# A change to a kernel

A Trainium2 kernel in Tile. Each change is traced through the code before it is run; then its result is given, and at the end why.

## The inputs

From the reference program:

~~~python
D_MODEL = 1024
BATCH = 1
SEQ = 512
DEPTH = 1
CHUNK = 64
N_META = 16
Q_BLOCK = 128
D_MIX = D_MODEL
FOX_HEADS = 8
FOX_HEAD_DIM = 64
FOX_WIDTH = FOX_HEADS * FOX_HEAD_DIM
HG_HEADS = 4
HG_EXPAND = 128
HG_HEAD_V = (D_MIX - FOX_WIDTH) // HG_HEADS
HG_K = HG_HEADS * HG_EXPAND
HG_V = HG_HEADS * HG_HEAD_V
D_FF = -(-8 * D_MODEL // (3 * 256)) * 256
EPS = 1e-6
MASK_VALUE = -1e30
LOG_F_MIN = -30.0
IN_SIZES = (FOX_WIDTH, FOX_WIDTH, FOX_WIDTH, FOX_HEADS, HG_K, HG_K, HG_V, HG_V)
IN_COLS = sum(IN_SIZES)
DEPTH_2 = 2
GRID_W = 64
CTX_LEN = 256
N_MIXERS = 2
HEAD_DIM = 64
DA_HEADS = D_MODEL // (2 * HEAD_DIM)
NA_HEADS = D_MODEL // HEAD_DIM
NA_WIN_ROWS = 8
NA_WIN_COLS = 16
D_FF_2 = ((8 * D_MODEL + 3 * 256 - 1) // (3 * 256)) * 256
ROPE_THETA = 10000.0
_drawn_inputs = setup_inputs
def setup_inputs(seed=0):
    out = dict(first_inputs(seed))
    for name, value in second_inputs(seed + 1).items():
        if name != "x":
            out[name + "_2"] = value
    return out
def setup_inputs(seed=0):
    import zlib
    import numpy as np
    out = dict(_drawn_inputs(seed))
    spreads = {}
    factors = {'norm_mix_w': 3.626,
     'hgrn_norm_w': 6.253,
     'norm_ffn_w': 4.3,
     'norm_final_w': 2.773,
     'norm_mix_2': 6.58,
     'norm_ffn_2': 3.185,
     'da_lambda_q1_2': 4.394,
     'da_lambda_k1_2': 8.0,
     'da_subln_2': 5.378,
     'na_rpb_2': 56.538,
     'norm_final_2': 8.144}
    for name, (base, spread) in spreads.items():
        noise = np.random.default_rng([zlib.crc32(name.encode()), seed]).standard_normal(out[name].shape)
        drawn = base * np.exp(spread * noise) if base else spread * noise
        out[name] = __import__('jax').numpy.asarray(drawn.astype(out[name].dtype))
    for name, factor in factors.items():
        out[name] = (out[name] * factor).astype(out[name].dtype)
    return out
~~~

## The kernel

This version passes the check below. Parts that the changes do not touch are left out, as marked.

~~~python
from contextlib import ExitStack
import numpy as np
import concourse.bass as bass
import concourse.tile as tile
from concourse import mybir
F32 = mybir.dt.float32
F32R = mybir.dt.float32r
BF16 = mybir.dt.bfloat16
U8 = mybir.dt.uint8
I32 = mybir.dt.int32
AF = mybir.ActivationFunctionType
ALU = mybir.AluOpType
AX = mybir.AxisListType
PSUM = bass.MemoryType.PSUM
DRAM = bass.MemoryType.DRAM
D = 1024
KT = D // 128
T = 512
NT = T // 128
CTX = 256
NM = 16
TM = NM + T
# ... lines 23 to 31 left out
NAK = CTX + 5 * 128
ADA_DELAY = 3000
def f32(ap):
    return ap.bitcast(F32)
class Pool:
    def __init__(self, es, tc, name, bufs, space=None, **tags):
        kw = {} if space is None else {"space": space}
        self.others = {}
        self.p, self.bufs, self.tags = es.enter_context(tc.tile_pool(name=name, bufs=bufs, **kw)), bufs, tags
    def tile(self, shape, dt, tag=None, name=None):
        tag = tag or name
        if tag in self.others:
            return self.others[tag].tile(shape, dt, tag, name)
        return self.p.tile(shape, dt, tag=tag, name=name, bufs=self.tags.get(tag, self.bufs))
class Kern:
    def __init__(self, ctx, tc, a, o):
        self.ctx, self.tc, self.nc, self.a, self.o = ctx, tc, tc.nc, a, o
        self.dmaq = 0
        self.const = Pool(ctx, tc, "const", 1)
        self.dram = Pool(ctx, tc, "dram", 1, DRAM)
# ... lines 52 to 54 left out
        self.ps = Pool(ctx, tc, "ps", 1, PSUM, acc=2)
        self.pss = None
        ctx.callback(lambda: self.pss.close())
        self.tmp = Pool(ctx, tc, "tmp", 4)
# ... lines 59 to 64 left out
        self.ps.others = {t: p for t in tags}
# ... lines 66 to 69 left out
    def mm(self, out, lhsT, rhs, start, stop):
        self.nc.tensor.matmul(out, lhsT, rhs, start=start, stop=stop)
# ... lines 72 to 86 left out
    def split(self, hi, lo, src, scale=None):
        self.nc.scalar.copy(hi, src)
        self.nc.vector.tensor_tensor(out=lo, in0=src, in1=f32(hi), op=ALU.subtract)
# ... lines 90 to 99 left out
    def rstd_rows(self, psp, acc, n, count, ptag="t"):
        nc = self.nc
        nt = -(-n // 128)
        ps = psp.tile([128, 512], F32, tag=ptag, name="ps_ss")
# ... lines 104 to 157 left out
        for c0, c1 in spans:
# ... lines 159 to 175 left out
    def block1_mix(self):
# ... lines 177 to 179 left out
        psp = self.ps
        xh, xl = [self.xtile(f"xh{k}") for k in range(KT)], [self.xtile(f"xl{k}") for k in range(KT)]
        es = ExitStack()
# ... lines 183 to 192 left out
        full, lat = ((0, 264), (264, 528)), ((NM, TM),)
        proj = lambda i, spans: self.proj_c(psp, a["w_in_c"][i], xh, xl, spans)
        tiles = [(NM + 128 * i, 128) for i in range(NT)] + [(0, NM)]
# ... lines 196 to 198 left out
        self.of = [mp.tile([128, T], F32, name=f"of{k}") for k in range(KT)]
        vst = mp.tile([128, NT + 1, FOX_H, 2, 64], F32R, name="vst")
        ffl = mp.tile([128, NT + 1, 8], F32, name="ffl")
        es = ExitStack()
        bp = Pool(es, tc, "h1", 1)
        ring = Pool(es, tc, "h1r", 2)
# ... lines 205 to 222 left out
        for h in range(HG_H):
            lf = bp.tile([128, TM], F32, name=f"hlf{h}")
            k0 = bp.tile([128, TM], F32, name=f"hk{h}")
            for ps, c0, c1 in proj(h, full):
                nc.scalar.activation(out=lf[:, c0:c1], in_=ps, func=AF.Sigmoid)
                nc.scalar.activation(out=k0[:, c0:c1], in_=ps, func=AF.Sigmoid, scale=-1.0)
# ... lines 229 to 231 left out
            hk.append(k0)
            hlf.append(lf)
        def silu(i, scale):
            q = bp.tile([128, T], F32, name=f"hqg{i}")
            for ps, c0, c1 in proj(i, lat):
# ... lines 237 to 241 left out
        for h in range(HG_H):
# ... lines 243 to 245 left out
            b = bp.tile([128, TM], F32, name=f"hb{h}")
            nc.vector.tensor_tensor_scan(out=b, data0=scanm, data1=lf, initial=0.0, op0=ALU.mult, op1=ALU.add)
            hb.append(b)
        hv = bp.tile([128, NT + 1, 512], F32, name="hv")
        for c in range(2):
            for ti, tn, ps in self.proj_t(psp, a["w_in_t"][c], 256, xh, xl, tiles):
                nc.scalar.copy(hv[:tn, ti, 256 * c:256 * c + 256], ps[:tn, :256])
        env = dict(bp=bp, ring=ring, psp=psp, lmask=lmask)
# ... lines 254 to 257 left out
        for c in (1, 0):
            w = 256 + 8 * c
            for ti, tn, ps in self.proj_t(psp, a["w_in_f"] if c else a["w_in_t"][2], w, xh, xl, tiles):
                v = ps[:tn, 0:256].rearrange("p (g e d) -> p g e d", g=2, e=2)
                for e in range(2):
                    dst = vst[:tn, ti, 4 * c + e:4 * c + 4:2]
                    self.split(dst[:, :, e], dst[:, :, 1 - e], v[:, :, e])
                if c:
                    nc.vector.tensor_tensor(out=ffl[:tn, ti], in0=ps[:tn, 256:264], in1=bias_f[:tn], op=ALU.add)
        es.close()
        es = ExitStack()
        bp = Pool(es, tc, "f1", 1)
        ring = Pool(es, tc, "f1r", 2, None, qs=4, ks=4)
# ... lines 271 to 273 left out
        nc.scalar.activation(out=fe, in_=fe, func=AF.Ln, bias=1.0)
        nc.vector.scalar_tensor_tensor(out=ffl, in0=ffl, scalar=0.0, in1=fe, op0=ALU.min, op1=ALU.subtract)
        lfT = bp.tile([8, TM], F32, name="lfT")
        ps = psp.tile([128, 512], F32, tag="acc", name="ps_lf")
        for i in range(NT):
            nc.tensor.transpose(ps[:8, 128 * i:128 * i + 128], ffl[:, i], self.ident)
        nc.scalar.copy(lfT[:, NM:], ps[:8])
        ps = psp.tile([128, 512], F32, tag="acc", name="ps_lfm")
        nc.tensor.transpose(ps[:8, :NM], ffl[:NM, NT], self.ident[:NM, :NM])
        nc.scalar.copy(lfT[:, :NM], ps[:8, :NM])
        one8 = bp.tile([8, TM], F32, name="one8")
        nc.gpsimd.memset(one8, 1.0)
        cT = bp.tile([8, TM], F32, name="cT")
        nc.vector.tensor_tensor_scan(out=cT, data0=one8, data1=lfT, initial=0.0, op0=ALU.mult, op1=ALU.add)
        nc.vector.tensor_scalar(out=cT, in0=cT, scalar1=-8.0, scalar2=None, op0=ALU.mult)
        cD = self.dram.tile([8, TM], F32, name="cD")
# ... lines 290 to 293 left out
        env = dict(ring=ring, psp=psp, proj=proj, vst=vst, cD=cD, causalb=causalb, full=full, lat=lat)
        job = self.fox_proj(0, env)
        for p in range(4):
            self.fox_pair(job, env)
            if p < 3:
                job = self.fox_proj(p + 1, env)
                if p == 2:
                    for k in (4, 5, 6, 7, 0, 1, 2):
                        self.out_split(k)
        self.out_split(3)
        es.close()
        mes.close()
    def fox_proj(self, p, env):
        nc, ring = self.nc, env["ring"]
        qt = ring.tile([128, 2, T], F32R, tag="qt", name="qt")
        kt = ring.tile([128, 2, TM], F32R, tag="kt", name="kt")
        for ps, c0, c1 in env["proj"](12 + 2 * p, env["full"]):
            self.split(kt[:, 0, c0:c1], kt[:, 1, c0:c1], ps)
# ... lines 312 to 333 stand in the diff
            pt = []
            for i in range(NT):
                nk = NM + 128 * (i + 1)
                off = NM * i + 64 * i * (i + 1)
                pi = pts[:, off:off + nk]
                pt.append(pi)
                cuts = (0, nk) if nk <= 512 else (0, 264, nk)
                mx = self.small.tile([128, 2], F32, tag="fmx", name="fmx")
# ... lines 342 to 350 stand in the diff
                                                   scalar=-3.0e38, op0=ALU.add, op1=ALU.max, accum_out=mx[:, j:j + 1])
                st = self.small.tile([128, 3], F32, tag="fst", name="fst")
                if len(cuts) == 3:
                    nc.vector.tensor_tensor(out=mx[:, 0:1], in0=mx[:, 0:1], in1=mx[:, 1:2], op=ALU.max)
                nc.vector.tensor_scalar(out=st[:, 0:1], in0=mx[:, 0:1], scalar1=-0.125, scalar2=None, op0=ALU.mult)
                nc.scalar.activation(out=pi, in_=pi, func=AF.Exp, scale=0.125, bias=st[:, 0:1], accum_out=st[:, 1:2])
                nc.vector.reciprocal(out=st[:, 2:3], in_=st[:, 1:2])
                nc.vector.tensor_scalar(out=pi, in0=pi, scalar1=st[:, 2:3], scalar2=None, op0=ALU.mult)
            po = psp.tile([128, 512], F32, tag="o", name="ps_o")
            for j in [NT] + list(range(NT)):
                r, c0, i0 = (NM, 0, 0) if j == NT else (128, NM + 128 * j, j)
                tp = psp.tile([128, 512], F32, tag="t", name="ps_t")
                for i in range(i0, NT):
                    nc.tensor.transpose(tp[:r, 128 * i:128 * i + 128], pt[i][:, c0:c0 + r], self.ident)
                ph = ring.tile([128, T], F32R, tag="ph", name="ph")
                pl = ring.tile([128, T], F32R, tag="pl", name="pl")
                s = slice(128 * i0, T)
                self.split(ph[:r, s], pl[:r, s], tp[:r, s])
                v = env["vst"][:r, j, h].rearrange("p u d -> p (u d)")
                self.mm(po[:, s], v, ph[:r, s], j == NT, False)
                self.mm(po[:, s], v, pl[:r, s], False, j == NT - 1)
            m, x = slice(64 * e, 64 * e + 64), slice(64 - 64 * e, 128 - 64 * e)
            nc.scalar.copy(oT[m], po[x])
            nc.vector.tensor_tensor(out=oT[m], in0=oT[m], in1=po[m], op=ALU.add)
    def out_split(self, k):
        self.mh[k], self.ml[k] = self.xtile(f"mh{k}", T), self.xtile(f"ml{k}", T)
        self.split(self.mh[k], self.ml[k], self.of[k])
    def hgrn_head(self, h, env, q, k, b, lf, hv, gate):
        nc = self.nc
        ring, psp, bp = env["ring"], env["psp"], env["bp"]
        vs = slice(128 * h, 128 * h + 128)
        blk = lambda t: t[:, NM:].rearrange("p (n t) -> p n t", t=128)
        bB, qB, kB = blk(b), q.rearrange("p (n t) -> p n t", t=128), blk(k)
        at = ring.tile([128, NT, 128], F32, tag="at", name="at")
        nc.gpsimd.memset(at, 0.0)
        off = 0
        for m in LEVELS:
# ... lines 388 to 401 left out
            for n in range(NT):
                self.mm(ps[:, 64 * n:64 * n + 64], kf[:, 128 * n:128 * n + 128], qf[:, 64 * n:64 * n + 64], True, True)
# ... lines 404 to 419 left out
        ps = psp.tile([128, 512], F32, tag="s", name="ps_a2")
        for n in range(NT):
            fl = lambda t: t[:, n].rearrange("p s u -> p (s u)")
            self.mm(ps[:, 128 * n:128 * n + 128], fl(ke), fl(qe), True, True)
        nc.vector.copy_predicated(out=at, mask=env["lmask"][:, off:off + 128][:, None, :].broadcast_to([128, NT, 128]),
                                  data=ps.rearrange("p (n t) -> p n t", t=128))
        kd = ring.tile([128, TM], F32, tag="kd", name="kd")
# ... lines 427 to 441 left out
        nc.scalar.copy(ktk[:, :384], tp[:, :384])
        nc.scalar.copy(ktk[:NM, 384:], tp[:NM, 384:])
        su = psp.tile([128, 512], F32, tag="t", name="ps_su")
        self.mm(su[:, 384:512], ktk[:NM, 384:512], hv[:NM, NT, vs], True, True)
        for n in range(NT - 1):
            self.mm(su[:, 128 * n:128 * n + 128], ktk[:, 128 * n:128 * n + 128], hv[:, n, vs], True, True)
        st = ring.tile([128, NT, 128], F32, tag="st", name="st")
# ... lines 449 to 457 left out
        oh = self.of[4 + h]
# ... lines 459 to 482 left out
        for part, kt in enumerate(FPARTS):
# ... lines 484 to 518 left out
    def block1_ffn(self):
        nc, a, tc = self.nc, self.a, self.tc
        es = ExitStack()
        psp = self.ps
# ... lines 523 to 534 left out
    def block_seam(self, psp, s):
# ... lines 536 to 539 left out
        for k in range(KT):
# ... lines 541 to 544 left out
            else:
                new = self.tmp.tile([128, T], F32, tag="t", name="sqa2")
                nc.vector.tensor_tensor(out=new, in0=acc2, in1=sq, op=ALU.add)
                acc2 = new
        ps = psp.tile([128, 512], F32, tag="t", name="ps_ss")
        for i in range(NT):
            self.mm(ps[:, i:i + 1], acc[:, 128 * i:128 * i + 128], self.ones[:, 0:1], True, True)
            self.mm(ps[:, 4 + i:5 + i], acc2[:, 128 * i:128 * i + 128], self.ones[:, 0:1], True, True)
# ... lines 553 to 561 left out
        for q in (1, 0):
            for i in range(NT):
                self.mm(pb[q][:, 128 * i:128 * i + 128], r[:, q, i:i + 1].broadcast_to([128, 128]), self.ident, True, True)
# ... lines 565 to 570 left out
        for k in range(KT):
            t = self.tmp.tile([128, T], F32, tag="t", name="nt")
            nc.vector.tensor_tensor(out=perm(t), in0=nat(s["h"][k]), in1=nat(pb[1]), op=ALU.mult)
            xh, xl = self.xtile(f"lh{k}", T), self.xtile(f"ll{k}", T)
            nc.scalar.activation(out=xh, in_=t, func=AF.Identity, scale=wl[:, k:k + 1], bias=sh[:, k:k + 1])
            nc.vector.tensor_scalar(out=t, in0=t, scalar1=wl[:, k:k + 1], scalar2=sh[:, k:k + 1], op0=ALU.mult, op1=ALU.add)
            nc.vector.tensor_tensor(out=xl, in0=t, in1=f32(xh), op=ALU.subtract)
            self.x0h.append(xh)
            self.x0l.append(xl)
        self.h2d = self.dram.tile([KT, 128, T], F32, name="h2d")
        for k in range(KT):
            t = self.tmp.tile([128, T], F32, tag="t", name="h2")
# ... lines 583 to 595 left out
    def ada_job(self, es):
        nc, a = self.nc, self.a
        pool = Pool(es, self.tc, "ada", 1, None, adaw=3)
        conds = []
        for i in range(2):
# ... lines 601 to 603 left out
            conds.append(t)
# ... lines 605 to 619 left out
    def layer0(self):
        nc, a, tc = self.nc, self.a, self.tc
        lat = dict(n=T, tags=("acc", "s"), xh=self.x0h, xl=self.x0l, gate=self.mod(0, 0, 2))
        ctx = dict(n=CTX, tags=("acc", "s"), gate=self.mod(0, 1, 2))
        self.cxp = Pool(self.ctx, tc, "cxn", 16)
        es = ExitStack()
        psp = self.ps
        bp = Pool(es, tc, "l0", 1)
        ces = ExitStack()
        cx = Pool(ces, tc, "l0c", 1)
        ctx["h"] = [cx.tile([128, CTX], F32, name=f"c{k}") for k in range(KT)]
        for k in range(KT):
            nc.sync.dma_start(ctx["h"][k], a["ctxT"][:, k])
        self.norm_x(psp, ctx, self.amod(0, 1, 1, 24), self.mod(0, 1, 0))
        ces.close()
# ... lines 635 to 638 left out
        nc.vector.tensor_reduce(out=ls[:, 0:2], in_=lj, axis=AX.X, op=ALU.add)
        nc.scalar.activation(out=ls[:, 0:2], in_=ls[:, 0:2], func=AF.Exp)
        nlam = bp.tile([128, 1], F32, name="nlam")
        nc.vector.tensor_tensor(out=nlam, in0=ls[:, 1:2], in1=ls[:, 0:1], op=ALU.subtract)
        nc.vector.tensor_scalar(out=nlam, in0=nlam, scalar1=-LAM_INIT, scalar2=None, op0=ALU.add)
# ... lines 644 to 650 stand in the diff
        od = self.dram.tile([6, 128, CTX + T], F32, name="od")
        def out_split(h, o):
            for st, c0 in ((ctx, 0), (lat, CTX)):
                n = st["n"]
                st["oh"][h], st["ol"][h] = self.xtile(f"oh{h}", n), self.xtile(f"ol{h}", n)
                if o is None:
                    t = self.tmp.tile([128, n], F32, tag="t", name="od")
                    nc.sync.dma_start(t, od[h, :, c0:c0 + n])
                else:
                    t = o[:, c0:c0 + n]
                self.split(st["oh"][h], st["ol"][h], t)
        hd = self.da_proj(0, env)
        for h in range(8):
            o, st = self.da_head(hd, env)
            if h < 7:
                hd = self.da_proj(h + 1, env)
            if h == 7:
                for k in range(6):
                    out_split(k, None)
                out_split(6, o6)
            self.da_norm(o, st, env)
            if h < 6:
                nc.sync.dma_start(od[h], o)
            elif h == 6:
                o6 = o
            else:
                out_split(7, o)
        es.close()
        self.scores_psum(s=3, t=2)
        es = ExitStack()
        psp = self.ps
        hl = Pool(es, tc, "hl", 1)
        hp = Pool(es, tc, "l0f", 10, None, g512=2, g256=2)
        lat["h"] = [hl.tile([128, T], F32, name=f"hl{k}") for k in range(KT)]
        hcp = Pool(es, tc, "hcp", 1)
        ctx["h"] = [hcp.tile([128, CTX], F32, name=f"hc{k}") for k in range(KT)]
        for k in range(KT):
            nc.sync.dma_start(lat["h"][k], self.h2d[k])
            nc.sync.dma_start(ctx["h"][k], a["ctxT"][:, k])
        self.proj_res(psp, a["da_wo"], [lat, ctx])
        self.norm_x(psp, lat, self.amod(0, 0, 4, 53), self.mod(0, 0, 3))
        self.norm_x(psp, ctx, self.amod(0, 1, 4, 53), self.mod(0, 1, 3))
        lat["gate"], ctx["gate"] = self.mod(0, 0, 5), self.mod(0, 1, 5)
        self.ffn(psp, hp, a["w_gu2"][0], [a[f"w_dn2_{p}"][0] for p in range(3)], [lat, ctx])
        lat["gate"] = self.mod(1, 0, 2)
        self.norm_x(psp, lat, self.amod(1, 0, 1, 32), self.mod(1, 0, 0))
        self.norm_x(psp, ctx, self.amod(1, 1, 1, 32), self.mod(1, 1, 0))
        self.h3d = self.dram.tile([KT, 128, T], F32, name="h3d")
        for k in range(KT):
            nc.sync.dma_start(self.h3d[k], lat["h"][k])
        self.lat, self.cx = lat, ctx
        es.close()
    def da_proj(self, h, env):
# ... lines 704 to 737 stand in the diff
                hi, lo = self.split_w(a["da_v"][h // 2, s], KT // 2, 256)
                wh += hi
                wl += lo
            self.da_vs = vs = [ring.tile([128, 6, 2, 128], F32R, tag="v", name="v") for _ in range(2)]
            for ti in range(0, 6, 2):
                ps = psp.tile([128, 2, 256], F32, tag="acc", name="ps_v")
                for tj in range(2):
                    sr, t0 = (ctx, 128 * tj) if ti < 2 else (lat, 128 * (ti + tj) - CTX)
                    for k in range(KT):
                        xh, xl = (sr[x][k][:, t0:t0 + 128] for x in ("xh", "xl"))
                        self.mm(ps[:, tj], xh, wh[k], k == 0, False)
                        self.mm(ps[:, tj], xh, wl[k], False, False)
# ... lines 750 to 760 stand in the diff
            nkt = 2 if q0 == 0 else 6
            nk = 128 * nkt
            pth = ring.tile([128, 6, 256], F32R, tag="pth", name="pth")
            ptl = ring.tile([128, 6, 256], F32R, tag="ptl", name="ptl")
            for i0, ni in ((0, 2),) if q0 == 0 else ((0, 1), (1, 1)):
                qt = q0 // 128 + i0
                sc = psp.tile([128, 3 * 512], F32, tag="s3", name="ps_sc")
                pm = ring.tile([128, 2 * (CTX + T)], F32, tag="pm", name="pm")
                maps = [(i, m) for i in range(ni) for m in range(2)]
                n = len(maps) * nk
# ... lines 771 to 780 stand in the diff
                for x, (i, m) in enumerate(maps):
                    c = slice(x * nk, (x + 1) * nk)
                    nc.scalar.activation(out=pm[:, c], in_=sc[:, c], func=AF.Exp, scale=0.125, bias=mx[:, x:x + 1],
                                         accum_out=sm[:, m, qt + i:qt + i + 1])
                w = self.small.tile([128, 2], F32, tag="dw", name="dw")[:, :ni]
                nc.vector.reciprocal(out=w, in_=sm[:, 1, qt:qt + ni])
                nc.vector.scalar_tensor_tensor(out=w, in0=w, scalar=env["nlam"], in1=sm[:, 0, qt:qt + ni], op0=ALU.mult, op1=ALU.mult)
                tp = psp.tile([128, 6, 128], F32, tag="t2", name="ps_t")
                for i in range(ni):
                    pc = pm[:, 2 * i * nk:(2 * i + 1) * nk]
                    nc.vector.scalar_tensor_tensor(out=pc, in0=pm[:, (2 * i + 1) * nk:(2 * i + 2) * nk], scalar=w[:, i:i + 1], in1=pc,
# ... lines 792 to 794 left out
                c = slice(128 * i0, 128 * (i0 + ni))
                self.split(pth[:, :nkt, c], ptl[:, :nkt, c], tp[:, :nkt * ni].rearrange("p (j i) t -> p j (i t)", i=ni))
            po = psp.tile([128, 512], F32, tag="o", name="ps_o")[:, :256]
            for j in range(nkt):
                self.mm(po, v[:, j, 0], pth[:, j], j == 0, False)
                self.mm(po, v[:, j, 1], pth[:, j], False, False)
                self.mm(po, v[:, j, 0], ptl[:, j], False, j == nkt - 1)
            nc.scalar.copy(o[:, q0:q0 + 256], po)
        return o, sm[:, 0]
    def da_norm(self, o, s, env):
        nc, psp = self.nc, env["psp"]
        sq = env["ring"].tile([128, CTX + T], F32, tag="osq", name="osq")
        nc.scalar.activation(out=sq, in_=o, func=AF.Square)
        ps = psp.tile([128, 512], F32, tag="o", name="ps_ss")
        for i in range(6):
            self.mm(ps[:, i:i + 1], sq[:, 128 * i:128 * i + 128], self.ones[:, 0:1], True, True)
# ... lines 811 to 814 left out
        self.rsqrt(r, ms)
        pb = psp.tile([128, 6, 128], F32, tag="t2", name="ps_rb")
        for i in range(6):
            self.mm(pb[:, i], r[:, i:i + 1].broadcast_to([128, 128]), self.ident, True, True)
        nc.vector.scalar_tensor_tensor(out=o, in0=o, scalar=env["subw"], in1=pb.rearrange("p i t -> p (i t)"), op0=ALU.mult, op1=ALU.mult)
# ... lines 820 to 833 stand in the diff
            for k in range(KT):
                t = ep.tile([128, 128], F32R, name=f"e{x}{k}")
# ... lines 836 to 853 stand in the diff
        hp = Pool(es, tc, "l1f", 14, None, g512=2)
        hl = Pool(es, tc, "hl1", 1)
        lat["h"] = [hl.tile([128, T], F32, name=f"hm{k}") for k in range(KT)]
        for k in range(KT):
            nc.sync.dma_start(lat["h"][k], self.h3d[k])
        self.proj_res(psp, a["na_wo"], [lat])
        self.norm_x(psp, lat, self.amod(1, 0, 4, 61), self.mod(1, 0, 3))
        lat["gate"] = self.mod(1, 0, 5)
        self.ffn(psp, hp, a["w_gu2"][1], [a[f"w_dn2_{p}"][1] for p in range(3)], [lat])
        rb = self.rstd_rows(psp, self.sumsq(lat["h"], T), T, D)
        for k in range(KT):
            t = self.tmp.tile([128, T], F32, tag="t", name="fin")
# ... lines 866 to 872 stand in the diff
        qt = ring.tile([128, 2, T], F32R, tag="qt", name="qt")
        wh, wl = self.split_w(a["na_qk"][p, 0], KT, 128)
        ps = psp.tile([128, 512], F32, tag="acc", name="ps_q")
        self.mm3(ps, wh, wl, lat["xh"], lat["xl"])
        nc.scalar.activation(out=qt[:, 0], in_=ps, func=AF.Copy, scale=0.125)
        nc.vector.scalar_tensor_tensor(out=qt[:, 1], in0=ps, scalar=0.125, in1=f32(qt[:, 0]), op0=ALU.mult, op1=ALU.subtract)
        kt = ring.tile([128, 2, NAK], F32R, tag="kt", name="kt")
        wh, wl = self.split_w(a["na_qk"][p, 1], KT, 128)
        ps = psp.tile([128, 512], F32, tag="acc", name="ps_k")
        self.mm3(ps, wh, wl, lat["xh"], lat["xl"])
        ends = ps.rearrange("p (h t) -> p h t", t=64)[:, 0:8:7]
        e2 = lambda u, c: kt[:, u, c:c + 128].rearrange("p (h t) -> p h t", t=64)
        self.split(kt[:, 0, 384:768], kt[:, 1, 384:768], ps[:, 64:448])
        for c in (256, 768):
            self.split(e2(0, c), e2(1, c), ends)
# ... lines 888 to 903 stand in the diff
                h, l = self.split_w(a["na_v"][p // 2, s], KT // 2, 256)
                wh += h
                wl += l
            vs = [ring.tile([128, 6, 2, 2, 64], F32R, tag="v", name="v") for _ in range(2)]
            self.na_vs = vs
            for ti in range(6):
                st = ctx if ti < 2 else lat
                if ti % 2 == 0:
                    ps = psp.tile([128, 2, 256], F32, tag="acc", name="ps_v")
                for k in range(KT):
                    xs = []
                    for x in (st["xh"][k], st["xl"][k]):
                        if ti < 2:
                            xs.append(x[:, 128 * ti:128 * ti + 128])
                        elif ti < 5:
                            xs.append(x[:, 64 + 128 * (ti - 2):192 + 128 * (ti - 2)])
                        else:
                            xs.append(env["ends"][len(xs)][k])
                    self.mm(ps[:, ti % 2], xs[0], wh[k], k == 0, False)
                    self.mm(ps[:, ti % 2], xs[0], wl[k], False, False)
                    self.mm(ps[:, ti % 2], xs[1], wh[k], False, k == KT - 1)
                if ti % 2:
                    v5 = ps.rearrange("p t (g e d) -> p t g e d", g=2, e=2)
# ... lines 927 to 938 stand in the diff
            nc.gpsimd.memset(bias[:, 0], 0.0)
            nc.sync.dma_start(bias[:, 1:5], a["na_bias"][h])
            pth = ring.tile([128, NT, 4, 128], F32R, tag="pth", name="pth")
            ptl = ring.tile([128, NT, 4, 128], F32R, tag="ptl", name="ptl")
# ... lines 943 to 954 stand in the diff
                                               op0=ALU.add, op1=ALU.max, accum_out=st[:, 0:1])
                nc.vector.tensor_scalar(out=st[:, 0:1], in0=st[:, 0:1], scalar1=-1.0, scalar2=None, op0=ALU.mult)
                nc.scalar.activation(out=pt, in_=pt, func=AF.Exp, bias=st[:, 0:1], accum_out=st[:, 1:2])
                nc.vector.reciprocal(out=st[:, 2:3], in_=st[:, 1:2])
                nc.vector.tensor_scalar(out=pt, in0=pt, scalar1=st[:, 2:3], scalar2=None, op0=ALU.mult)
                tp = psp.tile([128, 4, 128], F32, tag="t", name="ps_t")
                for j in range(4):
                    nc.tensor.transpose(tp[:, j], pt[:, 128 * j:128 * j + 128], self.ident)
                self.split(pth[:, i], ptl[:, i], tp)
            po = psp.tile([128, NT, 128], F32, tag="o", name="ps_o")
            for j, ((i0, s0), (i1, s1)) in enumerate((((0, 0), (3, 0)), ((0, 1), (3, 1)), ((0, 3), (1, 2)), ((1, 3), (2, 2)), ((2, 3), (3, 2)), ((0, 2), (3, 3)))):
# ... lines 966 to 971 left out
                    pick = lambda t: t.rearrange("p n j t -> p (n j) t")[:, f0:f1 + 1:f1 - f0]
                self.mm(out, vv, pick(pth), j == 0, False)
                self.mm(out, vv, pick(ptl), False, j == 5)
            mn, x = slice(64 * e, 64 * e + 64), slice(64 - 64 * e, 128 - 64 * e)
# ... lines 976 to 981 stand in the diff
def colv(v):
    return np.ascontiguousarray(np.asarray(v).reshape(-1, 128).T)
def tmaj(x):
    return np.ascontiguousarray(x.T.reshape(KT, 128, -1).transpose(1, 0, 2))
def layout(x, meta, norm_mix_w, w_in, fox_f_bias, hgrn_lb_raw, hgrn_norm_w, w_out, norm_ffn_w,
# ... lines 987 to 990 left out
    A = {}
    A["xT"] = tmaj(x[0])
    A["metaT"] = tmaj(meta)
    A["ident"] = np.eye(128, dtype=np.float32)
    A["cols"] = np.concatenate(
        [colv(norm_mix_w[0]), colv(norm_ffn_w[0]), colv(norm_final_w), colv(norm_mix_2[0]), colv(norm_mix_2[1]),
         colv(hgrn_lb_raw[0]), np.repeat(fox_f_bias, 128, 0), colv(hgrn_norm_w[0]),
         colv(norm_ffn_2[0]), colv(norm_ffn_2[1]), colv(norm_final_2), colv(da_subln_2[0])], 1)
    w = w_in[0]
    fq, fk, fv, ff, hq, hf, hi, hg = np.split(w, np.cumsum([512, 512, 512, 8, 512, 512, 512]), axis=1)
# ... lines 1001 to 1003 left out
    A["w_in_c"] = cmaj(np.concatenate(cols, 1))
    wt = cmaj(np.concatenate([hi, fv[:, :256]], 1), 256)
    A["w_in_t"] = np.ascontiguousarray(wt.reshape(3, 128, 2, 4, 256).transpose(0, 2, 1, 3, 4))
    wf = cmaj(np.concatenate([fv[:, 256:], ff], 1), 264)
    A["w_in_f"] = np.ascontiguousarray(wf.reshape(128, 2, 4, 264).transpose(1, 0, 2, 3))
    m = np.ones((128, TM), np.float32)
    m[:, [0] + [NM + 128 * i for i in range(NT)]] = 0
    A["scanm"] = m
    i = np.arange(128)
    A["causal"] = np.where(i[None, :] <= i[:, None], 0, -1e30).astype(np.float32)
    ms = []
    for lv in LEVELS:
        t = i.reshape(-1, 2, lv)[:, 1].reshape(-1)
        s = i[:, None]
        ms.append((s // (2 * lv) == t[None] // (2 * lv)) & (s % (2 * lv) < lv))
    ms.append((i[:, None] // 2 == i[None] // 2) & (i[:, None] <= i[None]))
    A["lmask"] = np.concatenate(ms, 1).astype(np.float32)
    A["w_out_c"] = cmaj(w_out[0])
    def gu(g, u):
        return np.ascontiguousarray(np.stack([cmaj(g), cmaj(u)], 1))
    def dn(w):
        out, f0 = [], 0
        for kt in FPARTS:
            out.append(cmaj(w[128 * f0:128 * (f0 + kt)]))
            f0 += kt
        return out
    A["w_gu1"] = gu(w_ffn_gate[0], w_ffn_up[0])
    for p, x_ in enumerate(dn(w_ffn_down[0])):
        A[f"w_dn1_{p}"] = x_
    A["w_gu2"] = np.stack([gu(ffn_w_gate_up_2[l][:, :FF], ffn_w_gate_up_2[l][:, FF:]) for l in range(2)])
    for p, x_ in enumerate(zip(*[dn(ffn_w_down_2[l]) for l in range(2)])):
        A[f"w_dn2_{p}"] = np.stack(x_)
    A["ada_w"] = np.ascontiguousarray(ada_w_2.transpose(0, 2, 1).reshape(2, 48, 128, D))
    A["ada_b"] = np.concatenate([colv(ada_b_2[0]), colv(ada_b_2[1])], 1)
    A["conds"] = np.stack([np.repeat(c_2, 128, 0), np.repeat(c_ctx_2[None], 128, 0)])
    A["ctxT"] = tmaj(ctx_2[0])
    A["lam"] = np.repeat(np.stack([da_lambda_q1_2[0], da_lambda_q2_2[0], da_lambda_k1_2[0], da_lambda_k2_2[0]])[None], 128, 0)
    d1 = np.concatenate([np.arange(16), 32 + np.arange(16)])
    wq = da_wqkv_2[0]
# ... lines 1043 to 1049 stand in the diff
    A["da_wo"] = cmaj(da_wo_2[0])
    t = np.arange(T)
# ... lines 1052 to 1058 stand in the diff
    A["na_wo"] = cmaj(na_wo_2[0])
    half = lambda h: 64 * h + np.arange(64)
    T3, Ts = np.concatenate([half(0), half(7)]), [np.arange(64, 192), np.arange(192, 320), np.arange(320, 448)]
    keys = [T3] + Ts + [T3]
    flat = np.concatenate([na_rpb_2[0].reshape(16, -1), np.full((16, 1), -1e30, np.float32)], 1)
    ix = np.full((4, 128, 256), 15 * 31)
    for q in range(4):
        tq, tk = 128 * q + np.arange(128), np.concatenate([keys[q], keys[q + 1]])
        rq, cq, rk, ck = tq % 8, tq // 8, tk % 8, tk // 8
        st = np.clip(cq - 8, 0, 48)[:, None]
        ok = (ck[None] >= st) & (ck[None] < st + 16)
        i_ = (rk[None] - rq[:, None] + 7) * 31 + np.clip(ck[None] - cq[:, None] + 15, 0, 30)
        ix[q] = np.where(ok, i_, 15 * 31)
    A["na_bias"] = np.ascontiguousarray(flat[:, ix.transpose(1, 0, 2)])
    return A
def kernel(**inputs):
# ... lines 1075 to 1078 left out
    a = {n: nc.dram_tensor(n, v.shape, mybir.dt.from_np(v.dtype), kind="ExternalInput").ap() for n, v in arrays.items()}
    out = nc.dram_tensor("out", (KT, 128, T), F32, kind="ExternalOutput").ap()
    with tile.TileContext(nc) as tc:
        with ExitStack() as ctx:
            k = Kern(ctx, tc, a, out)
# ... lines 1084 to 1090 left out
    return np.ascontiguousarray(y.transpose(2, 1, 0).reshape(1, T, D))
~~~

## The check

Each version is built for the chip and then run in the instruction-level simulator with its race detector on. The run must end, and the outputs must be finite and agree with the reference within bounds. A version can fail by a data race, a semaphore race, a deadlock, NaN or inf, wrong values, a read of memory that it has not written, or a refusal by the build. The simulator fills memory that was never written with NaN and refuses most reads of bytes that still belong to an earlier tile. Tile gives a tile its slot at its first write; tiles of one tag take their slots in the order in which the code first writes them, while other ready work may be reordered; a deadlock over slots is found when the kernel is built.

## Change 1, to the kernel above

~~~diff
--- before.py
+++ after.py
@@ -312,22 +312,35 @@
         for ps, c0, c1 in env["proj"](13 + 2 * p, env["lat"]):
             self.split(qt[:, 0], qt[:, 1], ps)
         job = []
-        for e in range(2):
+        for e, qk in enumerate(self.stack_qk(ring, qt, kt)):
             h = 2 * p + e
-            qs = ring.tile([128, T], F32R, tag="qs", name="qs")
-            ks = ring.tile([128, 2, TM], F32R, tag="ks", name="ks")
-            for u in range(2):
-                s = slice(64 * u, 64 * u + 64)
-                nc.sync.dma_start(f32(qs[s]), f32(qt[64 * e:64 * e + 64, u]))
-                nc.sync.dma_start(f32(ks[s]), f32(kt[64 * e:64 * e + 64]))
             cb = ring.tile([128, TM], F32, tag="cb", name="cb")
             nc.sync.dma_start(cb, env["cD"][h:h + 1].broadcast_to([128, TM]))
-            job.append((h, qs, ks, cb))
+            job.append((h, qk, cb))
         return job
+    def stack_qk(self, ring, qt, kt, low=False):
+        dma, out = self.nc.sync.dma_start, []
+        for e in range(2):
+            q = ring.tile([128, qt.shape[2]], F32R, tag="qs", name="qs")
+            k = ring.tile([128, kt.shape[2]], F32R, tag="ks", name="ks")
+            own, d = slice(64 * e, 64 * e + 64), 0 if low else 64 * e
+            for u, s in enumerate((slice(d, d + 64), slice(64 - d, 128 - d))):
+                dma(f32(q[s]), f32(qt[own, u]))
+                dma(f32(k[s]), f32(kt[own, 0]))
+            if low and e:
+                kl = ring.tile([64, kt.shape[2]], F32R, tag="kl", name="kl")
+                dma(f32(kl), f32(kt[own, 1]))
+            else:
+                kl = kt[own, 1]
+            out.append((q, k, q[d:d + 64], kl))
+        return out
+    def mm_scores(self, out, qk, q, k, last=True):
+        self.mm(out, qk[0][:, q], qk[1][:, k], True, False)
+        self.mm(out, qk[2][:, q], qk[3][:, k], False, last)
     def fox_pair(self, job, env):
         nc = self.nc
         ring, psp = env["ring"], env["psp"]
-        for h, qs, ks, cb in job:
+        for h, qk, cb in job:
             p, e = divmod(h, 2)
             oT = self.of[p]
             pts = ring.tile([128, NT * NM + 128 * 10], F32, tag="foxp", name="foxp")
@@ -342,9 +355,7 @@
                 for j, (c0, c1) in enumerate(zip(cuts, cuts[1:])):
                     ps = psp.tile([128, 512], F32, tag="s", name="ps_s")
                     w = c1 - c0
-                    q = qs[:, 128 * i:128 * i + 128]
-                    self.mm(ps[:, :w], q, ks[:, 0, c0:c1], True, False)
-                    self.mm(ps[:, :w], q, ks[:, 1, c0:c1], False, c1 != nk)
+                    self.mm_scores(ps[:, :w], qk, slice(128 * i, 128 * i + 128), slice(c0, c1), c1 != nk)
                     if c1 == nk:
                         self.mm(ps[:, w - 128:w], self.identb, env["causalb"], False, True)
                     nc.vector.tensor_tensor_reduce(out=pi[:, c0:c1], in0=ps[:, :w], in1=cb[:, c0:c1], scale=1.0,
@@ -644,7 +655,7 @@
         subw = bp.tile([128, 1], F32, name="subw")
         nc.vector.tensor_scalar(out=subw, in0=self.cols[:, 77:78], scalar1=1.0 - LAM_INIT, scalar2=None, op0=ALU.mult)
         rope = self.load(bp, "rope", a["rope"])
-        ring = Pool(es, tc, "l0r", 1, None, qs=4, ks=4, v=3, pm=2, of=3, qk=2, rw=2)
+        ring = Pool(es, tc, "l0r", 1, None, qs=4, ks=4, kt=2, kl=2, v=3, pm=2, of=3, rw=2)
         self.scores_psum(s3=1, t2=1)
         env = dict(psp=psp, ring=ring, rope=rope, nlam=nlam, subw=subw, lat=lat, ctx=ctx)
         lat["oh"], lat["ol"], ctx["oh"], ctx["ol"] = ([None] * KT for _ in range(4))
@@ -704,34 +715,25 @@
         nc, a = self.nc, self.a
         psp, ring, lat, ctx = env["psp"], env["ring"], env["lat"], env["ctx"]
         cos, sin = env["rope"][:, 0], env["rope"][:, 1]
-        st = [[], []]
+        qk = []
         for u in range(2):
             wh, wl = self.split_w(a["da_qk"][h, u], KT, 128)
-            pt = ring.tile([128, 2, CTX + T], F32R, tag="qk", name="qk")
+            pt = ring.tile([128, 2, CTX + T], F32R, tag="kt" if u else "qt", name="qk")
             pc = psp.tile([128, 512], F32, tag="acc", name="ps_qc")[:, :CTX]
             self.mm3(pc, wh, wl, ctx["xh"], ctx["xl"])
             self.split(pt[:, 0, :CTX], pt[:, 1, :CTX], pc)
             pl = psp.tile([128, 512], F32, tag="acc", name="ps_ql")
             self.mm3(pl, wh, wl, lat["xh"], lat["xl"])
             xs = ring.tile([128, T], F32, tag="rw", name="rw")
-            for d in (0, 64):
-                nc.scalar.copy(xs[d:d + 64], pl[64 - d:128 - d])
+            for d in range(0, 128, 32):
+                nc.scalar.copy(xs[d:d + 32], pl[d ^ 32:(d ^ 32) + 32])
             ta = self.tmp.tile([128, T], F32, tag="t", name="ta")
             nc.vector.tensor_tensor(out=ta, in0=pl, in1=cos, op=ALU.mult)
             nc.vector.tensor_tensor(out=xs, in0=xs, in1=sin, op=ALU.mult)
             nc.vector.tensor_tensor(out=ta, in0=ta, in1=xs, op=ALU.add)
             self.split(pt[:, 0, CTX:], pt[:, 1, CTX:], ta)
-            for m in range(2):
-                if u:
-                    t = ring.tile([128, 2, CTX + T], F32R, tag="ks", name="ks")
-                else:
-                    t = ring.tile([128, CTX + T], F32R, tag="qs", name="qs")
-                for p in range(2):
-                    s = slice(64 * p + 32 * m, 64 * p + 32 * m + 32)
-                    for w in range(2):
-                        d = 32 * p + 64 * w
-                        nc.sync.dma_start(f32(t[d:d + 32]), f32(pt[s] if u else pt[s, w]))
-                st[u].append(t)
+            qk.append(pt)
+        qk = self.stack_qk(ring, *qk, low=True)
         if h % 2 == 0:
             wh, wl = [], []
             for s in range(2):
@@ -750,11 +752,11 @@
                         self.mm(ps[:, tj], xl, wh[k], False, k == KT - 1)
                 for e in range(2):
                     self.split(vs[e][:, ti:ti + 2, 0], vs[e][:, ti:ti + 2, 1], ps[:, :, 128 * e:128 * e + 128])
-        return st[0], st[1], self.da_vs[h % 2]
+        return qk, self.da_vs[h % 2]
     def da_head(self, hd, env):
         nc = self.nc
         psp, ring = env["psp"], env["ring"]
-        qs, ks, v = hd
+        qk, v = hd
         o = ring.tile([128, CTX + T], F32, tag="of", name="of")
         sm = self.small.tile([128, 2, 6], F32, tag="dsum", name="dsum")
         for q0 in range(0, CTX + T, 256):
@@ -771,10 +773,8 @@
                 for x, (i, m) in enumerate(maps):
                     c0, c1 = x * nk, (x + 1) * nk
                     cuts = [c0] + [c for c in (512, 1024) if c0 < c < c1] + [c1]
-                    q = qs[m][:, 128 * (qt + i):128 * (qt + i) + 128]
                     for b0, b1 in zip(cuts, cuts[1:]):
-                        for u in range(2):
-                            self.mm(sc[:, b0:b1], q, ks[m][:, u, b0 - c0:b1 - c0], u == 0, u == 1)
+                        self.mm_scores(sc[:, b0:b1], qk[m], slice(128 * (qt + i), 128 * (qt + i) + 128), slice(b0 - c0, b1 - c0))
                 mx = self.small.tile([128, 4], F32, tag="dmx", name="dmx")[:, :len(maps)]
                 nc.vector.tensor_reduce(out=mx, in_=sc[:, :n].rearrange("p (x k) -> p x k", k=nk), axis=AX.X, op=ALU.max)
                 nc.vector.tensor_scalar(out=mx, in0=mx, scalar1=-0.125, scalar2=None, op0=ALU.mult)
@@ -820,14 +820,12 @@
     def layer1(self):
         nc, a, tc = self.nc, self.a, self.tc
         lat, ctx = self.lat, self.cx
-        oes = ExitStack()
-        op = Pool(oes, tc, "l1o", 1)
-        of = [op.tile([128, T], F32, name=f"ofn{k}") for k in range(KT)]
         es = ExitStack()
         psp = self.ps
-        ring = Pool(es, tc, "l1r", 1, None, qs=4, ks=3, v=3, bias=2, pt=3)
+        od = self.dram.tile([6, 128, T], F32, name="od1")
+        ring = Pool(es, tc, "l1r", 1, None, qs=4, ks=4, qt=2, kt=2, v=3, bias=2, pt=3, of=3)
         lat["oh"], lat["ol"] = [None] * KT, [None] * KT
-        env = dict(psp=psp, ring=ring, lat=lat, ctx=ctx, of=of)
+        env = dict(psp=psp, ring=ring, lat=lat, ctx=ctx)
         ep = Pool(es, tc, "l1e", 1)
         ends = [[], []]
         for u, x in enumerate(("xh", "xl")):
@@ -836,18 +834,24 @@
                 nc.gpsimd.tensor_copy(out=t.rearrange("p (h t) -> p h t", t=64), in_=f32(lat[x][k]).rearrange("p (h t) -> p h t", t=64)[:, 0:8:7])
                 ends[u].append(t)
         env["ends"] = ends
-        def out_split(p):
+        def out_split(p, o):
+            if o is None:
+                o = self.tmp.tile([128, T], F32, tag="t", name="od")
+                nc.sync.dma_start(o, od[p])
             lat["oh"][p], lat["ol"][p] = self.xtile(f"oh{p}", T), self.xtile(f"ol{p}", T)
-            self.split(lat["oh"][p], lat["ol"][p], of[p])
+            self.split(lat["oh"][p], lat["ol"][p], o)
         job = self.na_proj(0, env)
         for p in range(8):
-            self.na_pair(job, env)
+            o = self.na_pair(job, env)
             if p < 7:
                 job = self.na_proj(p + 1, env)
-            if p == 6:
-                for k in range(7):
-                    out_split(k)
-        out_split(7)
+            if p < 6:
+                nc.sync.dma_start(od[p], o)
+            else:
+                if p == 6:
+                    for k in range(6):
+                        out_split(k, None)
+                out_split(p, o)
         es.close()
         es = ExitStack()
         psp = self.ps
@@ -866,7 +870,6 @@
             nc.vector.scalar_tensor_tensor(out=t, in0=lat["h"][k], scalar=self.cols[:, 69 + k:70 + k], in1=rb, op0=ALU.mult, op1=ALU.mult)
             nc.sync.dma_start(self.o[k], t)
         es.close()
-        oes.close()
     def na_proj(self, p, env):
         nc, a = self.nc, self.a
         psp, ring, lat, ctx = env["psp"], env["ring"], env["lat"], env["ctx"]
@@ -888,16 +891,7 @@
         pc = psp.tile([128, 512], F32, tag="acc", name="ps_kc")[:, :CTX]
         self.mm3(pc, wh, wl, ctx["xh"], ctx["xl"])
         self.split(kt[:, 0, :CTX], kt[:, 1, :CTX], pc)
-        qs, ks = [], []
-        for e in range(2):
-            q = ring.tile([128, T], F32R, tag="qs", name="qs")
-            k = ring.tile([128, 2, NAK], F32R, tag="ks", name="ks")
-            for u in range(2):
-                s = slice(64 * u, 64 * u + 64)
-                nc.sync.dma_start(f32(q[s]), f32(qt[64 * e:64 * e + 64, u]))
-                nc.sync.dma_start(f32(k[s]), f32(kt[64 * e:64 * e + 64]))
-            qs.append(q)
-            ks.append(k)
+        qk = self.stack_qk(ring, qt, kt)
         if p % 2 == 0:
             wh, wl = [], []
             for s in range(2):
@@ -927,12 +921,12 @@
                     for g in range(2):
                         for e in range(2):
                             self.split(vs[g][:, ti - 1:ti + 1, e, e], vs[g][:, ti - 1:ti + 1, e, 1 - e], v5[:, :, g, e])
-        return p, qs, ks, self.na_vs[p % 2]
+        return p, qk, self.na_vs[p % 2]
     def na_pair(self, job, env):
         nc, a = self.nc, self.a
         psp, ring, lat = env["psp"], env["ring"], env["lat"]
-        p, qs, ks, v = job
-        oT = env["of"][p]
+        p, qk, v = job
+        oT = ring.tile([128, T], F32, tag="of", name="of")
         for e in range(2):
             h = 2 * p + e
             bias = ring.tile([128, 5, 256], F32, tag="bias", name="bias")
@@ -943,12 +937,10 @@
             for i in range(NT):
                 ps = psp.tile([128, 512], F32, tag="s", name="ps_s")
                 pt = ring.tile([128, 512], F32, tag="pt", name="pt")
-                q = qs[e][:, 128 * i:128 * i + 128]
                 c0 = 256 + 128 * i
                 cuts = ((0, 0, 512),) if i == 0 else ((0, 0, 256), (256, c0, 256))
                 for d, c, w in cuts:
-                    for u in range(2):
-                        self.mm(ps[:, d:d + w], q, ks[e][:, u, c:c + w], u == 0, u == 1)
+                    self.mm_scores(ps[:, d:d + w], qk[e], slice(128 * i, 128 * i + 128), slice(c, c + w))
                 st = self.small.tile([128, 3], F32, tag="nst", name="nst")
                 h2 = lambda t: t.rearrange("p (a b) -> p a b", b=256)
                 nc.vector.tensor_tensor_reduce(out=h2(pt), in0=h2(ps), in1=bias[:, 0:i + 2:i + 1], scale=1.0, scalar=-3.0e38,
@@ -976,6 +968,7 @@
             pf = po.rearrange("p n t -> p (n t)")
             nc.scalar.copy(oT[mn], pf[x])
             nc.vector.tensor_tensor(out=oT[mn], in0=oT[mn], in1=pf[mn], op=ALU.add)
+        return oT
 def cmaj(w, n=128):
     k, c = w.shape
     return np.ascontiguousarray(w.reshape(k // 128, 128, c // n, n).transpose(2, 1, 0, 3))
@@ -1043,7 +1036,7 @@
     qk = []
     for h in range(8):
         for u in range(2):
-            qk.append(wq[:, np.concatenate([1024 * u + 128 * h + 64 * m + d1 + 16 * p for p in range(2) for m in range(2)])])
+            qk.append(wq[:, np.concatenate([1024 * u + 128 * h + 64 * m + d1 + 16 * p for m in range(2) for p in range(2)])])
     A["da_qk"] = cmaj(np.concatenate(qk, 1)).reshape(8, 2, 128, KT, 128)
     halves = lambda w: np.ascontiguousarray(cmaj(w, 256).reshape(-1, 128, 2, 4, 256).transpose(0, 2, 1, 3, 4))
     A["da_v"] = halves(wq[:, 2048:])
@@ -1052,7 +1045,7 @@
     fr = (1.0 / (np.float32(10000.0) ** (np.arange(0, 32, 2, dtype=np.float32) / np.float32(32)))).astype(np.float32)
     row, colm = (t % 8).astype(np.float32), (t // 8).astype(np.float32)
     ang = np.concatenate([row[None] * fr[:, None], colm[None] * fr[:, None]], 0)
-    A["rope"] = np.ascontiguousarray(np.stack([np.tile(np.cos(ang), (4, 1)), np.repeat([-1, 1], 64)[:, None] * np.tile(np.sin(ang), (4, 1))], 1).astype(np.float32))
+    A["rope"] = np.ascontiguousarray(np.stack([np.tile(np.cos(ang), (4, 1)), np.tile(np.repeat([-1, 1], 32), 2)[:, None] * np.tile(np.sin(ang), (4, 1))], 1).astype(np.float32))
     wq = na_wqkv_2[0]
     A["na_qk"] = np.ascontiguousarray(np.stack([cmaj(wq[:, :1024]), cmaj(wq[:, 1024:2048])], 1))
     A["na_v"] = halves(wq[:, 2048:])
~~~

### Trace

1. Hunks in order.
- `fox_proj` calls `stack_qk`; the job holds `(h, qk, cb)`. New `stack_qk` uses tags qs, ks and kl. New `mm_scores` issues two matmuls, K=128 then K=64.
- `fox_pair` calls `mm_scores` into bank tag "s".
- The layer 0 ring drops `qk=2` and adds `kt=2, kl=2`; qt defaults to 1.
- `da_proj`: tile tags qt/kt, rotation in 32-row pieces, restacking through `stack_qk(low=True)`.
- `da_head`: unpacks `qk, v` and calls `mm_scores` into `sc`, three banks.
- `layer1`: pool l1o is gone; new DRAM tile od1, of=3, ks=4, qt=2, kt=2; `out_split` takes `o`.
- `na_proj`/`na_pair`: `stack_qk`, `mm_scores`, `oT` from the ring and returned.
- Host: column order of `da_qk`, sign pattern of `rope`.

2. `stack_qk`, low=False, e=0: own=0:64, d=0. The slices are (0:64) for u=0 and (64:128) for u=1. q[0:64]=q_hi, q[64:128]=q_lo, and k has k_hi in both halves. With e=1: own=64:128, d=64, so the slices are (64:128) and (0:64). q[64:128]=q_hi, q[0:64]=q_lo. The third item `q[d:d+64]` is q_hi in both cases. The fourth is `kt[own, 1]`, k_lo at start partition 64e. Both operands of the short matmul thus start at 0 or both at 64, the row positions the Trainium skill's TensorE page asks to match.

3. Is the sum still the score? The first matmul gives q_hi·k_hi + q_lo·k_hi and the second q_hi·k_lo. The old form also had q_lo·k_lo, a product of two rounding residues, far below the main terms. The value holds.

4. low=True: d=0 for both e, so q[0:64]=q_hi and q[64:128]=q_lo. For e=0, kl=`kt[0:64, 1]`. For e=1, `kl` is a [64, 768] tile filled by DMA from `kt[64:128, 1]`, starting at partition 0. Operand starts agree again. Every row of q, k and kl is written before use.

5. Accumulation flags. Fox: ps covers w columns, start on the first, stop `c1 != nk`, then the identb matmul closes when c1 == nk, as before. NA, i>0: columns 0:256 finish both matmuls before 256:512 issues start=True. That start clears the bank's bits, yet the first group is complete and its data stays. DA, nk=768: x=0 cuts 0:512, 512:768; x=1 cuts 768:1024, 1024:1536. Bank 1 holds the end of x=0 and the start of x=1, one after the other. No open group loses bits.

6. Can row tiles collide in a bank? The Trainium skill's PSUM page reports an error for two TensorE writes from different row tiles of one tiling mode in one bank × quadrant. In DA, bank 1 takes both maps. With low=True every short matmul sits at rows 0:64, so no 64-row tile at 64 meets one at 0. In fox and NA one ps belongs to one e; for e=1 the sequence is a 128-row tile, then rows 64:128, then a 128-row tile (the next cut or identb). The full tile occupies rows 64:128 too, so it is not a disjoint row tile of the same mode. A bank passing from e=0 to e=1 has the `tensor_tensor_reduce` read in between. The skill does not state the mixed-size case outright, so some doubt remains here.

7. Lifetimes, fox: kt is now read through `fox_pair`. The ring default is 2: kt(p+1) is written after `fox_pair(p)` in code, and kt(p+2) waits on pair p only. qs/ks take two per job out of 4. No cycle.

8. Lifetimes, layer 0: kt(h) takes one slot of 2 and is read by `da_head(h)` for m=0. kt(h+1) takes the other, and kt(2) waits for head 0, whose instructions come earlier. qt has 1 slot: qt(h) is read only by the DMAs of `stack_qk`, which precede da_proj(h+1). kl has 2 slots, one per head. No reader comes after the writer that needs its slot.

9. Space, layer 0: ks falls from 4×6144 to 4×3072, −12288. qk 2×6144 becomes qt+kt 3×6144, +6144; kl 2×3072, +6144. The net is 0 bytes. Fox ks falls by 4×2112. Layer 1: l1o −16384, of +6144, ks from 3×7168 to 4×3584 = −7168, kt +7168, qt +4096: −6144. Nothing grows.

10. Rotation. Host order is now m outer, p inner, so partition = 64m+32p+j. The partner of d is d^32: 0←32, 32←0, 64←96, 96←64, as the copy does; all starts are multiples of 32 and ScalarE may read PSUM. The sign `np.tile(np.repeat([-1, 1], 32), 2)` is −,+,−,+ over 32-row blocks, i.e. by p. The old sign was also − for p=0. `np.tile(cos, (4,1))` has period 32, unchanged. Map m lies in rows 64m:64m+64, the `own` slice of e=m. Query and key share this order, so the dot product is invariant.

11. Names in `da_proj`: `st` is removed; the V part uses `sr`. `qk` is rebound from the two-tile list to the result, after unpacking `*qk` as qt, kt. `qt.shape[2]` is 768. The loops between are printed or unchanged.

12. Layer 1 spill. p=0: `na_pair` writes oT rows 0:64 at e=0 and 64:128 at e=1, then returns; `nc.sync.dma_start(od[p], o)` reads all of it. p=5 fills od[5], the last of 6. p=6: after `na_proj(7)`, k=0..5 are loaded from od, then `out_split(6, o)`. p=7: `out_split(7, o)`. Does any index miss od1? None: 6 and 7 use the SBUF tile directly. The DRAM write and read are on one tile that Tile tracks, so the completion wait exists. Output xtiles are first written after na_proj(7), the same place as before.

13. Slots there: of=3 with at most two live. tmp "t" has 4 slots, each freed by its split. A load waiting for a tmp slot depends only on earlier splits. `es.close()` comes after the last split. `kt` of NA: 896 columns written as 0:256, 256:384, 384:768, 768:896, both u, so `kt[own, 1]` has no hole. Removing `oes` leaves no reader of `of` in the printed layer 1 code.

14. Weighing: no fault was found. The riskiest new access is the 64-row matmul at rows 64:128 accumulating into a bank just written by a full-row matmul; `own, d = slice(64 * e, 64 * e + 64), 0 if low else 64 * e` aligns its operands, and the low mode keeps the shared DA bank on one row position. The forecast is that the version passes, with the leftover doubt on that mixed row tiling.

Verdict before the run: it passes the check (chance of passing: 80 in 100).

### Result

The version passed the check.

## Why change 1 passed

A near version failed with a data race:

~~~text
PsumBankConflict: PSUM bank conflict (core 0): PE WRITE(ps_sc_7377) and the earlier PE WRITE(ps_sc_7377) both use PSUM bank 3, partitions 0-31, and nothing orders them: the earlier instruction is PE instruction #3757 and engine PE is only synchronized with PE instructions through #3659. PSUM collision: two Tensor Engine matmuls from different row tiles (stationary operands at SBUF partitions 0 and 64, tiling mode 64x128) write the same PSUM bank quadrant (partitions 0-127 and 0-127) without ordering. The PE array runs different row tiles of one tiling mode concurrently; on trn2 this is NRT error 1004 (PSUM_COLLISION) at 4 or more fp32 columns per matmul and silently wrong sums at 1-2 columns [cut]
~~~

From that version to this one (the hunks that bear on the fault; 5 others are left out):

~~~diff
--- before.py
+++ after.py
@@ -312,32 +312,34 @@
         for ps, c0, c1 in env["proj"](13 + 2 * p, env["lat"]):
             self.split(qt[:, 0], qt[:, 1], ps)
-        qs, ks = self.stack_qk(ring, qt, kt)
         job = []
-        for e in range(2):
+        for e, qk in enumerate(self.stack_qk(ring, qt, kt)):
             h = 2 * p + e
             cb = ring.tile([128, TM], F32, tag="cb", name="cb")
             nc.sync.dma_start(cb, env["cD"][h:h + 1].broadcast_to([128, TM]))
-            job.append((h, qs[e], ks[e], (qt, kt), cb))
+            job.append((h, qk, cb))
         return job
-    def stack_qk(self, ring, qt, kt):
-        qs, ks = [], []
+    def stack_qk(self, ring, qt, kt, low=False):
+        dma, out = self.nc.sync.dma_start, []
         for e in range(2):
             q = ring.tile([128, qt.shape[2]], F32R, tag="qs", name="qs")
             k = ring.tile([128, kt.shape[2]], F32R, tag="ks", name="ks")
-            own, other = slice(64 * e, 64 * e + 64), slice(64 - 64 * e, 128 - 64 * e)
-            for u, s in enumerate((own, other)):
-                self.nc.sync.dma_start(f32(q[s]), f32(qt[own, u]))
-                self.nc.sync.dma_start(f32(k[s]), f32(kt[own, 0]))
-            qs.append(q)
-            ks.append(k)
-        return qs, ks
-    def mm_scores(self, out, e, qs, ks, qk, q, k, last=True):
-        own = slice(64 * e, 64 * e + 64)
-        self.mm(out, qs[:, q], ks[:, k], True, False)
-        self.mm(out, qk[0][own, 0, q], qk[1][own, 1, k], False, last)
+            own, d = slice(64 * e, 64 * e + 64), 0 if low else 64 * e
+            for u, s in enumerate((slice(d, d + 64), slice(64 - d, 128 - d))):
+                dma(f32(q[s]), f32(qt[own, u]))
+                dma(f32(k[s]), f32(kt[own, 0]))
+            if low and e:
+                kl = ring.tile([64, kt.shape[2]], F32R, tag="kl", name="kl")
+                dma(f32(kl), f32(kt[own, 1]))
+            else:
+                kl = kt[own, 1]
+            out.append((q, k, q[d:d + 64], kl))
+        return out
+    def mm_scores(self, out, qk, q, k, last=True):
+        self.mm(out, qk[0][:, q], qk[1][:, k], True, False)
+        self.mm(out, qk[2][:, q], qk[3][:, k], False, last)
     def fox_pair(self, job, env):
         nc = self.nc
         ring, psp = env["ring"], env["psp"]
-        for h, qs, ks, qk, cb in job:
+        for h, qk, cb in job:
             p, e = divmod(h, 2)
             oT = self.of[p]
@@ -654,5 +656,5 @@
         nc.vector.tensor_scalar(out=subw, in0=self.cols[:, 77:78], scalar1=1.0 - LAM_INIT, scalar2=None, op0=ALU.mult)
         rope = self.load(bp, "rope", a["rope"])
-        ring = Pool(es, tc, "l0r", 1, None, qs=4, ks=4, kt=2, v=3, pm=2, of=3, rw=2)
+        ring = Pool(es, tc, "l0r", 1, None, qs=4, ks=4, kt=2, kl=2, v=3, pm=2, of=3, rw=2)
         self.scores_psum(s3=1, t2=1)
         env = dict(psp=psp, ring=ring, rope=rope, nlam=nlam, subw=subw, lat=lat, ctx=ctx)
@@ -732,5 +734,5 @@
             self.split(pt[:, 0, CTX:], pt[:, 1, CTX:], ta)
             qk.append(pt)
-        qs, ks = self.stack_qk(ring, *qk)
+        qk = self.stack_qk(ring, *qk, low=True)
         if h % 2 == 0:
             wh, wl = [], []
@@ -773,5 +775,5 @@
                     cuts = [c0] + [c for c in (512, 1024) if c0 < c < c1] + [c1]
                     for b0, b1 in zip(cuts, cuts[1:]):
-                        self.mm_scores(sc[:, b0:b1], m, qs[m], ks[m], qk, slice(128 * (qt + i), 128 * (qt + i) + 128), slice(b0 - c0, b1 - c0))
+                        self.mm_scores(sc[:, b0:b1], qk[m], slice(128 * (qt + i), 128 * (qt + i) + 128), slice(b0 - c0, b1 - c0))
                 mx = self.small.tile([128, 4], F32, tag="dmx", name="dmx")[:, :len(maps)]
                 nc.vector.tensor_reduce(out=mx, in_=sc[:, :n].rearrange("p (x k) -> p x k", k=nk), axis=AX.X, op=ALU.max)
~~~

The easiest place to break is `sc` in `da_head`. With `nk` = 768, bank 1 of the three takes columns 512:768 of map 0 and 768:1024 of map 1. With `nk` = 256, two maps share each of two banks. Each map ends with a 64-row matmul.

In the near version, `mm_scores` took `qk[0][own, 0, q]` and `qk[1][own, 1, k]`, with `own` starting at 64 for m=1. Map 0's short matmul used rows 0:64 and map 1's used rows 64:128, on one bank's quadrants. The message names exactly that: `ps_sc`, stationary operands at partitions 0 and 64, mode 64x128. Which pair of maps is likely one of these; it is not named. A full 128-row matmul stands between the two short ones in program order and did not count as ordering.

The rule is in the message and on the Trainium skill's PSUM page: different row tiles of one tiling mode may not write one bank × quadrant unordered.

Here `low=True` gives `d` = 0. `q[d:d+64]` starts at 0 for both maps, and map 1's low keys are moved by `dma(f32(kl), f32(kt[own, 1]))` into a 64-row tile at partition 0. In fox and NA, rows 64:128 remain, but each `ps` serves one `e`, and the vector read separates it from the next.

The trace in hindsight. The forecast was right, and step 6 decided it: "With low=True every short matmul sits at rows 0:64". Steps 4 and 5 supply the operand starts and the bank shared by both maps. Recounted, step 9's totals hold: 0 bytes in layer 0 and −6144 in layer 1. Step 5 follows only `nk` = 768; the `nk` = 256 case, two maps per bank, is left unexamined, but the same alignment covers it. The doubt in steps 6 and 14 about a 128-row matmul followed by one on rows 64:128 is settled for the checker, which accepts it in fox and NA; for the chip it remains unsettled.

To carry over. When a change adds matmuls with fewer than 128 contraction rows, list the stationary start partition of every short matmul that writes each PSUM bank × quadrant before it is read; differing starts in one tiling mode on one bank × quadrant need an ordering, and a full-row matmul between them did not supply it here.
